# A change to a kernel

A Trainium2 kernel in raw Bass. Each change is traced through the code before it is run; then its result is given, and at the end why.

## The inputs

From the reference program:

~~~python
D_MODEL = 1024
BATCH = 1
SEQ = 512
DEPTH = 2
GRID_W = 64
CTX_LEN = 256
N_MIXERS = 4
HEAD_DIM = 64
ATTN_SCALE = HEAD_DIM ** -0.5
ROPE_THETA = 10000.0
NORM_EPS = 1e-6
Q_BLOCK = 128
N_MOD = 6
DA_HEADS = D_MODEL // (2 * HEAD_DIM)
NA_HEADS = D_MODEL // HEAD_DIM
NA_ROWS_MAX = 8
NA_COLS = 16
LRU_WIDTH = D_MODEL
LRU_BLOCK = 256
LRU_BLOCKS = LRU_WIDTH // LRU_BLOCK
LRU_CONV = 4
LRU_C = 8.0
GQA_Q_HEADS = D_MODEL // HEAD_DIM
GQA_KV_HEADS = GQA_Q_HEADS // 4
D_FF = 4 * D_MODEL
N_MIXERS_2 = 2
N_ATT_LAYERS = (DEPTH + 1) // 2
N_SSM_LAYERS = DEPTH // 2
ATT_HEADS = 16
ATT_KV_HEADS = 4
ATT_GROUP = ATT_HEADS // ATT_KV_HEADS
ATT_DIM = ATT_HEADS * HEAD_DIM
ATT_IN_DIM = ATT_DIM + 2 * ATT_KV_HEADS * HEAD_DIM
WINDOW = 128
BLOCK = 128
SPAN = BLOCK + 2 * WINDOW
ROPE_BASE = 10000.0
ROPE_AXIS_DIM = HEAD_DIM // 2
SSM_D_INNER = 2 * D_MODEL
SSM_HEAD_DIM = 64
SSM_HEADS = SSM_D_INNER // SSM_HEAD_DIM
SSM_GROUPS = 4
SSM_GROUP_HEADS = SSM_HEADS // SSM_GROUPS
def setup_inputs(seed=0):
    out = dict(first_inputs(seed))
    for name, value in second_inputs(seed + 1).items():
        if name != "x":
            out[name + "_2"] = value
    return out
def setup_inputs(seed=0):
    import zlib
    import numpy as np
    out = dict(_drawn_inputs(seed))
    spreads = {}
    factors = {'norm1_g': 8.0,
     'norm2_g': 4.361,
     'a_q_norm_g': 8.0,
     'a_k_norm_g': 8.0,
     'a_lambda_q1': 8.0,
     'a_lambda_k1': 8.0,
     'a_lambda_q2': 8.0,
     'a_lambda_k2': 8.0,
     'a_subln_g': 8.0,
     'b_q_norm_g': 8.0,
     'b_k_norm_g': 8.0,
     'b_rpb': 54.398,
     'ctx_2': 6.304,
     'c_ctx_2': 3.811,
     'b_mod_2': 3.087,
     'att_sink_2': 8.0,
     'ssm_conv_b_2': 8.0,
     'ssm_d_2': 8.0,
     'ssm_norm_g_2': 33.51}
    for name, (base, spread) in spreads.items():
        noise = np.random.default_rng([zlib.crc32(name.encode()), seed]).standard_normal(out[name].shape)
        drawn = base * np.exp(spread * noise) if base else spread * noise
        out[name] = jnp.asarray(drawn.astype(out[name].dtype))
    for name, factor in factors.items():
        out[name] = (out[name] * factor).astype(out[name].dtype)
    return out
~~~

## The kernel

This version passes the check below. Parts that the changes do not touch are left out, as marked.

~~~python
from contextlib import ExitStack, contextmanager
import numpy as np
import concourse.bass as bass
from concourse import mybir
P = 128
D = 1024
KD = D // P
LAT_TILES, CTX_TILES = 4, 2
TOK_TILES = LAT_TILES + CTX_TILES
N_LAT, N_CTX = LAT_TILES * P, CTX_TILES * P
N_TOK = N_LAT + N_CTX
GRID_W = 64
HEAD_DIM = 64
PAIRS = D // (2 * HEAD_DIM)
SLAB_K, SLAB_N = 4, 512
# ... lines 16 to 35 left out
class Sem:
    def __init__(self, handle, credit=0):
        self.h = handle
        self.n = credit
class Chain:
    def __init__(self, eng, sem, start=0):
        self.eng, self.sem, self.start, self.k = eng, sem, start, 0
# ... lines 43 to 48 left out
class Stream:
    def __init__(self, count, half):
        self.count, self.half = count, half
# ... lines 52 to 68 left out
def load_half(K, sp, g, h, src, first=False):
# ... lines 70 to 80 left out
def stream_loads(K, sp, stage, load_mod=None):
# ... lines 82 to 109 left out
def engines(K):
    if K.shared is not None:
        yield K.shared
    else:
        with K.nc.Block() as block:
            yield block
# ... lines 116 to 118 left out
        K.shared = block
        yield
        K.shared = None
        K.feed = None
class Feed:
    def __init__(self, lo, evacuated=None, operand=None):
        self.lo, self.evacuated, self.operand = lo, evacuated, operand
    def by_features(self, kk, k_tiles):
        return self.operand is not None and kk < k_tiles - SLAB_K
    def feature(self, K, pe, kk, j, nt):
# ... lines 129 to 134 left out
        if kk == 0 and j in (2, 4):
            self.operand.evacuated(K, pe, j // 2)
    def ready(self, K, pe, kk, k, j):
        if self.operand is not None:
            if j == 0:
                pe.wait_ge(K.feat_lo.h, self.lo + kk + k + 1)
        elif kk + k == 0:
            pe.wait_ge(K.feat_lo.h, self.lo + j + 1)
# ... lines 143 to 150 stand in the diff
        if len(self.classes) == 2:
            return K.bank[2 * k + c if k < 4 else 6 + c]
        return K.bank[(0, 2, 4, 5)[k] if k < 4 else 6 + k % 2]
    def evacuated(self, K, pe, k, c=None):
        pe.wait_ge(K.feat_done.h, self.ft0 + len(self.classes) * k + (len(self.classes) if c is None else c + 1))
# ... lines 156 to 166 stand in the diff
class Norm:
    def __init__(self, K, kind, tiles, out, rows=None, junk=None):
        self.kind, self.tiles, self.out = kind, tiles, out
        self.rows, self.loaded = rows, K.small_loaded.n
        self.n = len(tiles)
        self.added = None
        self.rooted = False
        self.junk = junk or K.relu_mlp[:, :, :]
        self.seen = self.scaled = 0
        self.ss0, self.sd0, self.rs0, self.nr0, self.ga0 = K.sums_done.n, K.std_done.n, K.rstd_done.n, K.normed.n, K.gained.n
        for s in (K.std_done, K.rstd_done, K.normed) + ((K.sums_done,) if kind == "layer" else ()):
            s.n += self.n
# ... lines 179 to 190 left out
    def normalise(self, K, dve):
# ... lines 192 to 194 left out
        dve.wait_ge(K.std_done.h, self.sd0 + j + 1)
        dve.reciprocal(K.rstd[:, t:t + 1], K.lnms[:, t:t + 1]).then_inc(K.rstd_done.h, 1)
        dve.wait_ge(K.rstd_done.h, self.rs0 + j + 1)
        if j == 0:
            dve.wait_ge(K.gained.h, self.ga0)
        if self.rows is not None:
            gain, bias = self.rows
# ... lines 202 to 222 left out
    def roots(self, K, act):
# ... lines 224 to 228 left out
        for j, t in enumerate(self.tiles):
# ... lines 230 to 237 left out
            link(act.activation(self.junk.rearrange("p a b -> p (a b)"), K.x[:, t, :], ACT.Square,
                                accum_out=K.ssum[:, t:t + 1]))
# ... lines 240 to 250 left out
class Affine:
    def __init__(self, K, src, tiles, gain, bias):
        self.src, self.tiles, self.gain, self.bias = src, tiles, gain, bias
        self.ga0, self.loaded, self.n, self.i = K.gained.n, K.small_loaded.n, len(tiles), 0
        K.gained.n += 2 * self.n
# ... lines 256 to 268 left out
    feed, K.feed = K.feed, None
# ... lines 270 to 274 left out
class Stage:
    def __init__(self, K, stream, next_stream, chunked=False, unrolled=False):
        self.g0, self.stream, self.next_stream = K.slabs, stream, next_stream
        self.chunked, self.unrolled = chunked, unrolled
        K.slabs += stream.count
        self.last, self.before_turns = next_stream is None, False
# ... lines 281 to 296 left out
def gemm_stage(K, stream, nxt, k_tiles, tiles, evacuate, evac_on, hi_t=None, lo_t=None, hold=False, norm=None, affine=None, behind=None, turning=None,
# ... lines 298 to 309 left out
    mm0, ev0 = K.mm_done.n, freed.n
# ... lines 311 to 410 left out
    K.held = st.g0 + stream.count if hold else None
# ... lines 412 to 424 left out
def mlp_stage(K, stream, nxt, tiles, mod=None, hold=False, norm=None):
# ... lines 426 to 429 left out
    mm0, re0, sq0, uh0, ul0, sc0 = (s.n for s in (K.mm_done, K.relu_done, K.sq_done, K.u_hi_done, K.u_lo_done, K.scaled))
# ... lines 431 to 440 left out
    def load_mod(sp, c, half, again=True):
# ... lines 442 to 472 left out
    with engines(K) as block:
# ... lines 474 to 550 left out
        def _(pe):
# ... lines 552 to 577 left out
            def chunk(c, fed):
# ... lines 579 to 618 left out
                for j, t in enumerate(tiles):
                    pe.wait_ge(K.scaled.h, sc0 + 2 * nt * c + j + 1)
# ... lines 621 to 630 left out
    K.held = st.g0 + 2 * chunks if hold and not st.last else None
# ... lines 632 to 641 left out
    if on_dve:
        K.mod_product.n += 2 * KD * chunks
        for s in (K.mod_turned, K.mod_summed):
# ... lines 645 to 651 stand in the diff
    tiles = TOK_TILES if ctx else LAT_TILES
    cols = tiles * P
    feat = feat or K.feat
# ... lines 655 to 664 stand in the diff
            dve.wait_ge(K.feat_done.h, ft0 + len(classes) * (k + 1))
            dve.tensor_copy(dst_hi[:, k, 0:cols], feat[:, k % 2, 0:cols]).then_inc(K.feat_hi.h, 1)
            dve.wait_ge(K.feat_hi.h, fh0 + k + 1)
            dve.tensor_tensor(dst_lo[:, k, 0:cols], feat[:, k % 2, 0:cols], dst_hi[:, k, 0:cols].bitcast(F32),
                              ALU.subtract).then_inc(K.feat_lo.h, 1)
            if pairs is not None and k + 2 < k_tiles:
                pairs.pair(K, dve, k + 2)
# ... lines 672 to 675 left out
    with engines(K) as block:
        if loads:
# ... lines 678 to 683 stand in the diff
        @block.vector
        def _(dve):
            if norm is not None:
                norm.rest(K, dve)
            lo_parts(dve)
        @block.scalar
# ... lines 690 to 700 stand in the diff
                for c, (cls, t0, n) in enumerate(classes):
                    act.wait_ge(K.turned.h, tr0 + len(classes) * k + c + 1)
                    if k >= 2:
                        act.wait_ge(K.feat_lo.h, fl0 + k - 1)
                    bank = operand.bank(K, k, c)
                    out = feat[:, k % 2, t0 * P:(t0 + n) * P]
                    if scale is None:
                        ins = act.activation(out, bank[:, 0:n * P], ACT.Copy)
                    else:
                        b = {} if bias is None else {"bias": bias(k, cls)}
                        ins = act.activation(out, bank[:, 0:n * P], ACT.Identity, scale=scale(k, cls), **b)
                    ins.then_inc(K.feat_done.h, 1)
                if held is not None and k == 5:
                    split_hi(K, act, held, 1)
            if affine is not None:
# ... lines 716 to 721 stand in the diff
                        pe.wait_ge(K.scaled.h, K.scaled.n)
                    gate_rows(K, pe, gate, cls)
            pe.wait_ge(K.added.h, K.scaled.n)
# ... lines 725 to 727 left out
            if norm is not None and pairs is None:
                pe.wait_ge(K.normed.h, norm.nr0 + tiles)
            for k in range(4 if feeds else k_tiles):
                operand.turn(K, pe, k)
# ... lines 732 to 740 left out
        K.feed = Feed(fl0, operand=operand) if late is None else LateFeed(fl0, operand, late, K.scale_done.n)
class Modulation:
    def __init__(self, layer, w, first=0):
        self.layer, self.w, self.first = layer, w.rearrange("(k p) n -> p k n", p=P), first
# ... lines 745 to 762 left out
class LateRows:
    BLOCKS = ((0, 2), (1, 3))
    def __init__(self, K, us0, ro0, mt0, ld0):
        self.us0, self.ro0, self.mt0, self.ld0 = us0, ro0, mt0, ld0
# ... lines 767 to 793 left out
class LateFeed(Feed):
    def __init__(self, lo, operand, late, summed):
        Feed.__init__(self, lo, operand=operand)
        self.late, self.summed = late, summed
# ... lines 798 to 822 left out
def start_stage(K, x, ctx, first, w_mod, groups, rpb, lambdas, norm):
# ... lines 824 to 831 left out
    late = LateRows(K, us0, ro0, mt0, ld0)
# ... lines 833 to 929 left out
    K.held = 0
# ... lines 931 to 937 left out
def gate_evacuations(K, act, mm0, classes, scale=1.0):
    for cls in range(classes):
        act.wait_ge(K.mm_done.h, mm0 + cls + 1)
        for half in range(2):
            act.activation(K.gate[:, cls, half * 512:(half + 1) * 512], K.bank[6 - 2 * cls + half][:, :], ACT.Copy, scale=scale)\
               .then_inc(K.gate_done.h, 1)
def scale_stage(K, part, gain_at=None, bias_at=None):
# ... lines 945 to 961 left out
class PairNorm:
    def __init__(self, K, src):
        self.src, self.n = src, PAIRS
        self.sd0, self.rs0, self.nr0 = K.std_done.n, K.rstd_done.n, K.normed.n
        K.std_done.n += 1
        K.rstd_done.n += 1
        K.normed.n += PAIRS
# ... lines 969 to 995 left out
def heads_gemm_stage(K, stream, nxt, parts, gains, rope=None, bias=False):
# ... lines 997 to 1000 left out
    loads = 2 + (2 if rope else 0)
# ... lines 1002 to 1004 left out
    class Part:
        def __init__(self, n0, n1, tiles, gain):
            self.n0, self.n1, self.tiles, self.gain, self.nt = n0, n1, tiles, gain, len(tiles)
            self.rotated = [t for t in tiles if rope and gain is not None and t < LAT_TILES]
            self.mm, self.ev = K.mm_done.n, K.evacuated.n
            self.sq, self.ss, self.rs, self.nm = K.sq_done.n, K.sums_done.n, K.rstd_done.n, K.normed.n
            self.sw, self.ro, self.dc, self.pc, self.sd = K.swapped.n, K.rotated.n, K.dve_chain.n, K.pool_chain.n, K.std_done.n
            slabs = n1 - n0
            K.mm_done.n += (self.nt - 1) * slabs
            K.evacuated.n += self.nt * slabs
            if gain is not None:
                for s in (K.sq_done, K.sums_done, K.std_done, K.rstd_done, K.normed, K.pool_chain):
                    s.n += self.nt * slabs
                for s in (K.swapped, K.rotated, K.dve_chain):
                    s.n += len(self.rotated) * slabs
    parts = [Part(*p) for p in parts]
    assert parts[-1].n1 == stream.count and not st.last
    with engines(K) as block:
# ... lines 1023 to 1071 left out
        def _(act):
            def root(p, n, j):
                i = (n - p.n0) * p.nt + j
                act.wait_ge(K.sums_done.h, i + (p.ss + 1))
                act.activation(K.head_ln[:, j % 2, 0:heads], K.head_ss[:, j % 2, 0:heads], ACT.Sqrt, bias=K.eps6[:, 0:1],
                               scale=1.0 / HEAD_DIM).then_inc(K.std_done.h, 1)
# ... lines 1078 to 1168 left out
    K.held = st.g0 + stream.count
class Turning:
    def __init__(self, K, widths):
        self.widths = widths
        self.ev0, self.sw0, self.ro0, self.dc0 = K.evacuated.n, K.swapped.n, K.rotated.n, K.tap_done.n
        n = LAT_TILES * len(widths)
        for s in (K.swapped, K.rotated, K.tap_done):
            s.n += n
# ... lines 1177 to 1180 left out
        cols = slice(n * SLAB_N, n * SLAB_N + w)
# ... lines 1182 to 1209 left out
    def __init__(self, pair, tile, keys, masks=None, unrotated=()):
        self.pair, self.tile, self.keys, self.masks, self.unrotated = pair, tile, keys, masks or {}, unrotated
        self.nk = len(keys)
        self.at = (0, self.nk)
# ... lines 1214 to 1236 left out
def turn_stage(K, items, loads=(), rounded=(), copies=(), bias=False):
    sm0, st0, sr0, sg0 = K.small_loaded.n, K.src_turned.n, [s.n for s in K.src_read], K.staged.n
    copied = len(items) - len(copies)
    (g_held, K.held), used = (K.held, None), 2 * K.slabs
# ... lines 1241 to 1314 left out
def attention_stage(K, units, q_of, k_of, values, out, diff=False, bias=False, sink=False, mod=None, squares=False, context=None):
    nc = K.nc
    N = len(units)
# ... lines 1318 to 1528 left out
            def finish(v):
                u = units[v]
                dve.wait_ge(K.o_done.h, at(K.o_done, v))
                if diff:
                    ins = dve.tensor_scalar(out(u.pair, u.tile), OB[:, 0:P], K.p_inv[:, v % 4, 0:1], None, ALU.mult)
                else:
                    link(dve.tensor_copy(K.inv_rows[:, :], OB[:, P:2 * P]))
                    ins = dve.tensor_tensor(out(u.pair, u.tile), OB[:, 0:P], K.inv_rows[:, :], ALU.mult)
                ins.then_inc(K.o_read.h, 1)
# ... lines 1538 to 1576 left out
def split_stage(K, src, tiles, gate, gate_scale=1.0):
    fh0, fl0, mm0 = K.feat_hi.n, K.feat_lo.n, K.mm_done.n
    classes = 2 if tiles > LAT_TILES else 1
# ... lines 1580 to 1602 left out
    K.feed = Feed(fl0, (K.gate_done.h, K.gate_done.n))
# ... lines 1604 to 1622 left out
GROUP_HEADS = 8
SSM_HEADS = SSM_GROUPS * GROUP_HEADS
GROUP_W = GROUP_HEADS * HEAD_DIM
# ... lines 1626 to 1644 left out
class Steps:
    def __init__(self, K):
        self.mm0, self.dv0, self.ac0, self.tr0, self.re0 = (s.n for s in (K.cb_done, K.sums_done, K.act_chain, K.turned, K.relu_done))
        self.H2 = 2 * SSM_HEADS
        K.relu_done.n += 1
        K.cb_done.n += 2
        K.turned.n += 1
        K.sums_done.n += 6
        K.act_chain.n += 4
# ... lines 1654 to 1684 left out
        act.activation(e, e, ACT.Exp, scale=-1.0).then_inc(K.act_chain.h, 1)
        act.wait_ge(K.act_chain.h, self.ac0 + 3)
        act.activation(e, e, ACT.Ln, bias=K.one[:, 0:1]).then_inc(K.act_chain.h, 1)
# ... lines 1688 to 1711 left out
def conv_stage(K, stream, nxt):
# ... lines 1713 to 1716 left out
    mm0, xw0, cv0, si0, bt0, br0 = (s.n for s in (K.mm_done, K.xt_written, K.conv_done, K.silu_done, K.back_done, K.back_read))
# ... lines 1718 to 1878 left out
class Update:
    def __init__(self, group, direction, tile, slot, first):
        self.g, self.d, self.tile, self.slot, self.first = group, direction, tile, slot, first
SLOTS = 2 * LAT_TILES
# ... lines 1883 to 1885 left out
READY = (2, 1, 3, 0)
B_ORDER = (4, 5, 0, 3, 1, 2)
B_AT = {t: i for i, t in enumerate(B_ORDER)}
def state_updates():
    context = lambda g, i, slot: Update(g, *CTX_ORDER[i], slot, i < 2)
    updates = [context(0, i, -1) for i in range(4)]
    for g in range(SSM_GROUPS):
        for j, (d, t) in enumerate(LAT_ORDER):
# ... lines 1894 to 1896 left out
            elif g + 1 < SSM_GROUPS:
                updates += [context(g + 1, 2 * (j - SLOTS + 2) + i, slot) for i in range(2)]
    return updates
def scan_loads(K, d_skip):
    with engines(K) as block:
        @block.sync
        def _(sp):
            sp.wait_ge(K.conv_done.h, K.conv_done.n)
            sp.wait_ge(K.silu_done.h, K.silu_done.n)
            sp.wait_ge(K.back_done.h, K.back_done.n)
            for out, src in ((K.d_skip[:, :], d_skip.partition_broadcast(P)), (K.tri[:, :, :], K.c_tri), (K.ones[:, :], K.c_ones),
# ... lines 1908 to 1913 stand in the diff
    N = G * SLOTS
    updates = state_updates()
    in_slot = lambda s: [k for k, u in enumerate(updates) if u.slot == s]
# ... lines 1917 to 1923 stand in the diff
    bc8 = lambda ap: ap.unsqueeze(2).to_broadcast([P, GH, HEAD_DIM])
    tri = [K.tri[:, 0, :], K.tri[:, 1, :]]
    cols = lambda t, g: K.x_tok[:, t, g * GROUP_W:(g + 1) * GROUP_W]
# ... lines 1927 to 1930 left out
    yd = lambda p: K.x_tok[:, LAT_TILES + p % 2, 0:GROUP_W]
    tile_at = lambda p: (p // LAT_TILES, READY[p % LAT_TILES])
# ... lines 1933 to 1943 stand in the diff
                sp.wait_ge(K.z_stored[j].h, K.z_stored[j].n)
            for p in range(G * LAT_TILES):
                g, t = tile_at(p)
                if g:
                    sp.wait_ge(*upto(K.ss_done, p - LAT_TILES + 1))
                sp.dma_start(K.z_g[:, t, :], K.z_dram[t * P:(t + 1) * P, g * GROUP_W:(g + 1) * GROUP_W]).then_inc(K.z_tile[t].h, 16)
        @block.gpsimd
        def _(pool):
            def scaled_for_state(k):
                u = updates[k]
                if k >= 4:
                    pool.wait_ge(*upto(K.st_done, k - 3))
                pool.tensor_tensor(view(K.xdts[:, k % 4, :]), view(cols(u.tile, u.g)), bc8(K.dts[:, at(u.d, u.tile, u.g):][:, 0:GH]),
                                   ALU.mult).then_inc(K.xdts_done.h, 1)
            def whole(p):
                g, t = tile_at(p)
                pool.wait_ge(*upto(K.yd_read, p + 1))
                pool.wait_ge(*upto(K.y_added, complete(p) + 1))
                pool.tensor_tensor(y_of(t, g), y_of(t, g), yd(p), ALU.add).then_inc(K.y_whole.h, 1)
# ... lines 1963 to 1968 left out
            for s in range(N):
                g, d, t = lat(s)
                first = s % SLOTS < LAT_TILES
                if first:
                    p = g * LAT_TILES + READY.index(t)
                    if g and t:
                        pool.wait_ge(*upto(K.y_done, p - LAT_TILES + 1))
                    elif g > 1:
                        pool.wait_ge(*upto(K.y_done, p - 2 * LAT_TILES + 1))
# ... lines 1978 to 1991 left out
        def _(pe):
# ... lines 1993 to 2057 left out
            for s in range(N):
# ... lines 2059 to 2071 left out
                if g + 1 < G:
                    if j == 1:
                        pe.wait_ge(*upto(K.cb_read, g + 1))
# ... lines 2075 to 2083 left out
        def _(act):
            def take_B(g, part, bank):
                n = (4, 2)[part]
                act.wait_ge(*upto(K.turned, 2 * g + part + 1))
                if g:
                    act.wait_ge(*upto(K.st_done, last_use(B_ORDER[4 * part:4 * part + 4], g - 1) + 1))
                act.activation(K.B_tok[:, 4 * part:4 * part + n, :].rearrange("p t n -> p (t n)"), bank[:, 0:n * P], ACT.Copy)\
                   .then_inc(K.b_read.h, 1)
            def decays(k):
# ... lines 2093 to 2096 left out
                for h in range(GH):
                    c = (d * LAT_TILES + t) * H32 + g * GH + h
                    ins = act.activation(K.decay[:, k % 3, h, :], K.bank[2 * (k % 2) + h // 4][:, h % 4 * P:(h % 4 + 1) * P], ACT.Exp,
# ... lines 2100 to 2111 stand in the diff
            act.preload_act_table_set(EXP)
            take_B(0, 0, K.bank[7])
# ... lines 2114 to 2118 left out
            first = (G - 1) * LAT_TILES
            for s in range(N):
# ... lines 2121 to 2123 left out
                elif s + 2 == N:
                    act.preload_act_table(ACT.Sqrt)
                    act.wait_ge(*upto(K.ss_done, first))
                    act.activation(K.y_std[:, 0:first], K.y_ss[:, 0:first], ACT.Sqrt, bias=K.eps5[:, 0:1], scale=1.0 / GROUP_W)\
                       .then_inc(K.std_done.h, 1)
                else:
                    act.wait_ge(*upto(K.rstd_done, 1))
                    for p in range(0, first // 2, 2):
                        scaled(p)
                if g + 1 < G and j in (2, 5):
                    take_B(g + 1, j // 4, K.bank[7])
                if j % 2:
                    p = s // 2
                    act.wait_ge(*upto(K.yd_done, s + 1))
                    if p >= 2:
                        act.wait_ge(*upto(K.y_whole, p - 1))
                    act.activation(yd(p), K.bank[4][:, :], ACT.Copy).then_inc(K.yd_read.h, 1)
                if s - 2 in whole_in:
# ... lines 2142 to 2155 stand in the diff
            def take_product(g, bank):
                dve.wait_ge(*upto(K.cb_done, g + 1))
                dve.tensor_copy(K.cbT[:, :, :].rearrange("p t n -> p (t n)"), bank[:, :]).then_inc(K.cb_read.h, 1)
                dve.wait_ge(*upto(K.cb_read, g + 1))
# ... lines 2160 to 2169 left out
            def update(k):
                u = updates[k]
                state = K.state[:, u.g % 2, u.d, :]
                if u.first:
                    dve.wait_ge(*upto(K.st_done, k + 1))
                    dve.tensor_copy(state, K.bank[6][:, :]).then_inc(K.state_done.h, 1)
                    return
                dve.wait_ge(*upto(K.state_done, last_before(k) + 1))
                c = TOT + at(u.d, u.tile, u.g)
                link(dve.tensor_tensor(view(state), view(state), bc8(K.cs_exp[:, c:c + GH]), ALU.mult))
                dve.wait_ge(*upto(K.st_done, k + 1))
                dve.tensor_tensor(state, state, K.bank[6][:, :], ALU.add).then_inc(K.state_done.h, 1)
# ... lines 2182 to 2191 stand in the diff
                    r = (2 * d + part) * LAT_TILES * GH
                    ins = dve.tensor_copy(K.a_twice[:, :, r:r + LAT_TILES * GH].rearrange("p g (t h) -> p g t h", h=GH),
# ... lines 2194 to 2229 left out
            for s in range(N):
# ... lines 2231 to 2235 left out
                dve.tensor_tensor(view(K.y_tmp[s % 2][:, :]), view(K.bank[5][:, :]), bc8(K.cs_exp[:, CS + at(d, t, g):][:, 0:GH]), ALU.mult)\
                   .then_inc(K.y_read.h, 1)
# ... lines 2238 to 2245 left out
                if s - 1 in whole_in:
                    finish(whole_in[s - 1])
                if j == 4 and g + 1 < G:
                    apart(g + 1)
                if s + 2 == N:
                    first = (G - 1) * LAT_TILES
                    dve.wait_ge(*upto(K.std_done, 1))
# ... lines 2253 to 2273 stand in the diff
def load_stage(K, pairs):
    sm0 = K.small_loaded.n
    with K.nc.Block() as block:
        @block.sync
        def _(sp):
            for out, src in pairs:
                sp.dma_start(out, src).then_inc(K.small_loaded.h, 16)
            sp.wait_ge(K.small_loaded.h, sm0 + 16 * len(pairs))
    K.small_loaded.n += 16 * len(pairs)
CREDIT = 8
R_BYTES = 84480
NORM1_AT, NORM2_AT, SUBLN_AT = 4 * KD, 6 * KD, 8 * KD
MIX_GAIN_AT, MIX_BIAS_AT, FF_GAIN_AT, FF_BIAS_AT = (8 * KD + 1 + n for n in (0, 2 * KD, 4 * KD, 5 * KD))
def program(nc, A, out):
    K = Kernel()
    K.nc = nc
    K.shared = K.feed = K.held = None
    with ExitStack() as ctx:
        def place(name, shape, offset, dtype=F32):
            return nc.alloc_sbuf_tensor_at(name, shape, dtype, offset=offset)
        top = -(-nc.sbuf_base // 32) * 32
        end = nc.sbuf_usable_end
        class Cursor:
            def __init__(self, at, end=end):
                self.at, self.end = at, end
            def put(self, name, shape, dtype=F32):
                tensor = place(name, shape, self.at, dtype)
                self.at += -(-4 * int(np.prod(shape[1:])) // 32) * 32
                assert self.at <= self.end, (name, self.at, self.end)
                return tensor
# ... lines 2304 to 2311 left out
        R = region(R_BYTES)
        X = region(tile_bytes)
        K.x = place("x", [P, TOK_TILES, D], X)
        c = Cursor(H)
        K.hT_hi = c.put("hT_hi", [P, KD, N_TOK], F32R)
        K.hT_lo = c.put("hT_lo", [P, KD, N_TOK], F32R)
        K.raw = [keep(f"raw{h}", [P, SLAB_K, SLAB_N]) for h in range(2)]
        K.w_hi = [keep(f"w_hi{h}", [P, SLAB_K, SLAB_N], F32R) for h in range(2)]
        K.w_lo = [keep(f"w_lo{h}", [P, SLAB_K, SLAB_N], F32R) for h in range(2)]
        K.ident = keep("ident", [P, P])
        K.modT_all = keep("modT_all", [P, 4 * 6 * KD, 2])
        K.vecs = keep("vecs", [P, 3 * P])
        K.cT = keep("cT", [P, 2, KD, 2])
        K.eps6 = keep("eps6", [P, 1])
        K.eps5 = keep("eps5", [P, 1])
        K.one = keep("one", [P, 1])
        K.eps_ln = keep("eps_ln", [P, 1])
        K.ssum = keep("ssum", [P, 8])
        K.lnms = keep("lnms", [P, 8])
        K.rstd = keep("rstd", [P, 8])
        K.mod_scale = keep("mod_scale", [P, KD, 2])
        K.mod_bias = place("mod_bias", [P, KD, 2], kept.at)
        K.pair_ss = place("pair_ss", [P, PAIRS, TOK_TILES], kept.at)
        K.head_ss = keep("head_ss", [P, 2, 32])
        K.pair_std = place("pair_std", [P, PAIRS, TOK_TILES], kept.at)
        K.head_ln = keep("head_ln", [P, 2, 32])
        K.head_rstd = keep("head_rstd", [P, 2, 32])
        K.neg_max = keep("neg_max", [P, 4, 2])
        K.p_sum = keep("p_sum", [P, 4, 2])
        K.p_inv = keep("p_inv", [P, 4, 2])
        K.sink_exp = keep("sink_exp", [P, 4, 2])
        K.ctx_min = keep("ctx_min", [P, 4, 2])
        K.mod_sum = keep("mod_sum", [P, 6, 2])
        K.lam_sum = keep("lam_sum", [P, 2])
        K.neg_lam = keep("neg_lam", [P, 1])
        K.sub_gain = keep("sub_gain", [P, 1])
        K.ln_stats = keep("ln_stats", [P, TOK_TILES, 2, 6])
        K.ln_mv = keep("ln_mv", [P, TOK_TILES, 2])
        qkv_end = R + TOK_TILES * 3 * D * 4
        c = Cursor(R, R + R_BYTES)
        K.mod_first = [c.put(f"mod_first{b}", [P, KD, SLAB_N]) for b in range(3)]
        c = Cursor(qkv_end, R + R_BYTES)
        K.vec_in = c.put("vec_in", [P, 3, P])
        K.cexp = c.put("cexp", [P, 4 * KD])
        K.first_rows = [c.put("first_rows0", [P, 2, SLAB_N]), place("first_rows1", [P, 2, SLAB_N], qkv_end + 4 * 2 * N_TOK)]
        assert c.at <= qkv_end + 4 * 2 * N_TOK
        K.xhat = place("xhat", [P, TOK_TILES, D], R + 4 * 2 * SLAB_N)
        K.xhat_far = place("xhat_far", [P, TOK_TILES, D], R + 48 * 1024)
        K.out_gain = place("out_gain", [P, D], qkv_end)
        K.out_bias = place("out_bias", [P, D], qkv_end + 4 * D)
        K.ff_gain = place("ff_gain", [P, D], R + 4 * 1024)
        K.ff_bias = place("ff_bias", [P, D], R + 8 * 1024)
        K.mix_gain = place("mix_gain", [P, D], R + 28 * 1024)
        K.mix_bias = place("mix_bias", [P, D], R + 36 * 1024)
        K.feat = place("feat", [P, 2, N_TOK], qkv_end)
        c = Cursor(R, R + R_BYTES)
        K.scaled_buf = c.put("scaled_buf", [P, 2, SLAB_N])
        K.uT_hi = c.put("uT_hi", [P, SLAB_K, N_TOK], F32R)
        K.uT_lo = c.put("uT_lo", [P, SLAB_K, N_TOK], F32R)
        K.relu_mlp = c.put("relu_mlp", [P, 2, SLAB_N])
        K.sq = c.put("sq", [P, 2, SLAB_N])
# ... lines 2373 to 2375 left out
        K.gate = c.put("gate", [P, 2, D])
        K.mod_wide = c.put("mod_wide", [P, KD, 6 * P])
        K.mod_row_wide = place("mod_row_wide", [P, 6 * P], c.at)
        K.mod_acc = c.put("mod_acc", [P, 2, 6 * P])
# ... lines 2380 to 2469 left out
        c = Cursor(R, R + R_BYTES)
        K.dt_w_hi = c.put("dt_w_hi", [P, KD, 2 * SSM_HEADS], F32R)
        K.dt_w_lo = c.put("dt_w_lo", [P, KD, 2 * SSM_HEADS], F32R)
        K.dtT = c.put("dtT", [2 * SSM_HEADS, N_TOK])
        c = Cursor(qkv_end + 4 * 2 * N_TOK, R + R_BYTES)
        K.dt_w = c.put("dt_w", [P, KD, 2 * SSM_HEADS])
        K.dt_bias = c.put("dt_bias", [P, 2 * SSM_HEADS])
        K.a_neg = c.put("a_neg", [P, 2 * SSM_HEADS])
        K.conv_rows = c.put("conv_rows", [P, P])
# ... lines 2479 to 2485 stand in the diff
        K.x_dram = nc.dram_tensor("x_rest", [N_LAT, D], F32).ap()
        K.rel_dram = nc.dram_tensor("rel_table_rest", [2 * PAIRS * (REL_ROWS + 2) * P], F32).ap()
        K.skewed = nc.dram_tensor("skewed_rest", [2 * PAIRS, 2, GRID_W, 2 * N_ROWS, GRID_W], F32).ap()
        K.z_dram = nc.dram_tensor("z_rest", [N_LAT, SSM_INNER], F32).ap()
        K.credited = []
        def sem(name, credit=CREDIT):
            s = Sem(ctx.enter_context(nc.semaphore(name)), credit)
            if credit:
                K.credited.append(s)
            return s
# ... lines 2496 to 2511 left out
        K.scaled = sem("scaled")
# ... lines 2513 to 2572 left out
        K.yd_read = sem("yd_read")
        K.yo_done = sem("yo_done")
        K.y_read = sem("y_read")
        K.st_done = sem("st_done")
# ... lines 2577 to 2582 stand in the diff
        K.scan_staged = sem("scan_staged")
        K.bd_done = sem("bd_done")
        K.y_added = sem("y_added")
        K.z_tile = [sem(f"z_tile{t}", 0) for t in range(LAT_TILES)]
        K.cb_done = sem("cb_done")
        K.cb_read = sem("cb_read")
        K.y_done = sem("y_done")
        K.ss_done = sem("ss_done")
# ... lines 2591 to 2606 left out
        def modulated(first_shift):
            return dict(scale=lambda k, cls: K.mod_scale[:, k, cls:cls + 1],
                        bias=lambda k, cls: K.modT[:, first_shift * KD + k, cls:cls + 1])
# ... lines 2610 to 2640 left out
        with together(K):
            clear_stage(K)
            late = start_stage(K, A["x"][0], A["ctx"][0], streams[0], A["w_mod"][0],
# ... lines 2644 to 2689 left out
            turn_stage(K, [turned_in_place(K.qkv2, t, h * 4 * P, -SCALE) for t in every for h in range(2)]
                       + [turned_in_place(K.roped, t, h * 4 * P, -SCALE) for t in latent for h in range(2)]
                       + [doubled_keys(t) for t in every], copies=[doubling(t) for t in every],
                       loads=[(K.sink_b[:, :], A["att_sink_2"][0].partition_broadcast(P)), (K.near_mask[:, :, :], A["const_near_mask"])],
# ... lines 2694 to 2720 left out
            operand_stage(K, x_at, KD, True, K.hT_hi, K.hT_lo, **normalised(), norm=norm)
            conv_stage(K, **next_streams())
            scan_loads(K, A["ssm_d_2"][0])
            gemm_stage(K, **next_streams(), k_tiles=KD, tiles=latent, evac_on="act", behind=K.xt_written,
# ... lines 2725 to 2733 stand in the diff
                          (K.mix_gain[:, :], A["ln_mix_g_2"][1]), (K.mix_bias[:, :], A["ln_mix_b_2"][1])), (K.turned.h, K.turned.n))
            affine = Affine(K, K.x, latent, K.ff_gain, K.ff_bias)
            norm = Norm(K, "layer", latent, K.xhat)
            gemm_stage(K, **next_streams(), k_tiles=16, tiles=latent, evacuate=gated, evac_on="dve", hi_t=K.yT_hi, lo_t=K.yT_lo,
                       hold=True, norm=norm, affine=affine)
            scale_stage(K, 4, MIX_GAIN_AT + KD, MIX_BIAS_AT + KD)
            operand_stage(K, xhat_at, KD, False, K.hT_hi, K.hT_lo, **normalised(), norm=norm, gate=5, gate_scale=1 / ALPHA,
# ... lines 2741 to 2775 left out
def kernel(**inputs):
# ... lines 2777 to 2782 left out
    for name in _INS:
        a = _np.ascontiguousarray(inputs[name])
        arrays[f"in_{name}"] = a
        A[name] = nc.dram_tensor(f"in_{name}", a.shape, _mybir.dt.from_np(a.dtype), kind="ExternalInput").ap()
    for name, a in constants().items():
        arrays[f"const_{name}"] = a
        A[f"const_{name}"] = nc.dram_tensor(f"const_{name}", a.shape, _mybir.dt.from_np(a.dtype), kind="ExternalInput").ap()
# ... lines 2790 to 2793 left out
~~~

## The check

Each version is built for the chip and then run in the instruction-level simulator with its race detector on. The run must end, and the outputs must be finite and agree with the reference within bounds. A version can fail by a data race, a semaphore race, a deadlock, NaN or inf, wrong values, a read of memory that it has not written, or a refusal by the build. The simulator fills memory that was never written with NaN and refuses most reads of bytes that still belong to an earlier tile.

## Change 1, to the kernel above

~~~diff
--- before.py
+++ after.py
@@ -143,8 +143,8 @@
             if j == 4:
                 pe.wait_ge(*self.evacuated)
 class Operand:
-    def __init__(self, K, src, k_tiles, classes, gate, pairs=None):
-        self.pairs = pairs
+    def __init__(self, K, src, k_tiles, classes, gate, pairs=None, scan=None):
+        self.pairs, self.scan = pairs, scan
         self.src, self.k_tiles, self.classes, self.gate = src, k_tiles, classes, gate
         self.ft0, self.ga0 = K.feat_done.n, K.gate_done.n
     def bank(self, K, k, c):
@@ -156,11 +156,15 @@
     def turn(self, K, pe, k):
         if self.pairs is not None:
             pe.wait_ge(K.normed.h, self.pairs.nr0 + k + 1)
+        if self.scan is not None:
+            self.scan.pe_group(pe, k)
         for c, (cls, t0, n) in enumerate(self.classes):
             if k >= 4:
                 self.evacuated(K, pe, k - (1 if len(self.classes) == 2 else 2), c)
-            elif self.gate and k >= 2:
+            elif self.gate and k >= 2 and self.scan is None:
                 pe.wait_ge(K.gate_done.h, self.ga0 + 2 * len(self.classes))
+            if self.scan is not None and k == 4:
+                pe.wait_ge(K.gate_done.h, self.ga0 + 2)
             for t in range(n):
                 mm = pe.transpose(self.bank(K, k, c)[:, t * P:(t + 1) * P], self.src(t0 + t, k), K.ident[:, :])
             mm.then_inc(K.turned.h, 1)
@@ -645,7 +649,7 @@
             s.n += 2 * chunks
         K.mod_loaded[1].n += 16 * chunks
 def operand_stage(K, src, k_tiles, ctx, dst_hi, dst_lo, scale=None, bias=None, norm=None, affine=None, feat=None, gate=None, gate_scale=1.0,
-                  loads=(), feeds=True, by_pairs=False, late=None):
+                  loads=(), feeds=True, by_pairs=False, late=None, scan=None):
     nc = K.nc
     sm0 = K.small_loaded.n
     classes = [(0, 0, LAT_TILES)] + ([(1, LAT_TILES, CTX_TILES)] if ctx else [])
@@ -655,10 +659,14 @@
     held, K.held = K.held, None
     scaled = K.scale_done.n
     pairs = norm if by_pairs else None
-    operand = Operand(K, src, k_tiles, classes, gate is not None, pairs)
+    operand = Operand(K, src, k_tiles, classes, gate is not None, pairs, scan)
     tr0, ft0, fh0, fl0, mm0 = (s.n for s in (K.turned, K.feat_done, K.feat_hi, K.feat_lo, K.mm_done))
     def lo_parts(dve):
         for k in range(k_tiles):
+            if scan is not None and k == 1:
+                scan.dve_last_gating(dve)
+            if scan is not None and k == 4:
+                scan.dve_last_group(dve)
             if late is not None and k == SLAB_K:
                 late.sums(K, dve, 1)
                 dve.wait_ge(K.rel_loaded.h, 32)
@@ -678,6 +686,8 @@
             @block.sync
             def _(sp):
                 sp.wait_ge(K.added.h, K.scaled.n)
+                if scan is not None:
+                    scan.sp_regions(sp)
                 for out, src in loads:
                     sp.dma_start(out, src).then_inc(K.small_loaded.h, 16)
                 sp.wait_ge(K.small_loaded.h, sm0 + 16 * len(loads))
@@ -690,11 +700,15 @@
         def _(act):
             if norm is not None:
                 norm.roots(K, act)
-            if gate is not None:
+            if gate is not None and scan is None:
                 act.wait_ge(K.scaled.h, K.scaled.n)
                 gate_evacuations(K, act, mm0, len(classes), gate_scale)
             act.wait_ge(K.scale_done.h, scaled)
             for k in range(k_tiles):
+                if scan is not None and k == 2:
+                    scan.act_gate(act)
+                    gate_evacuations(K, act, mm0, len(classes), gate_scale)
+                    scan.act_last_group(act)
                 if late is not None and k == SLAB_K:
                     late.copies(K, act, 1)
                     act.wait_ge(K.scale_done.h, scaled + 1)
@@ -716,6 +730,8 @@
                 act.wait_ge(K.gained.h, affine.ga0 + affine.n)
         @block.tensor
         def _(pe):
+            if scan is not None:
+                scan.pe_banks(pe)
             if gate is not None:
                 for cls in range(len(classes)):
                     if cls:
@@ -1908,6 +1924,10 @@
                              (K.order_mask[:, :, :], K.c_order_mask), (K.scan_sel[:, :, :], K.c_scan_sel)):
                 sp.dma_start(out, src).then_inc(K.small_loaded.h, 16)
     K.small_loaded.n += 80
+class ScanEnd:
+    def __init__(self, act_last_group, dve_last_gating, dve_last_group, pe_group, pe_banks, act_gate, sp_regions):
+        self.act_last_group, self.dve_last_gating, self.dve_last_group = act_last_group, dve_last_gating, dve_last_group
+        self.pe_group, self.pe_banks, self.act_gate, self.sp_regions = pe_group, pe_banks, act_gate, sp_regions
 def scan_stage(K):
     nc = K.nc
     GH, G, H32 = GROUP_HEADS, SSM_GROUPS, SSM_HEADS
@@ -1917,7 +1937,7 @@
     base = {s: s.n for s in (K.small_loaded, K.scan_staged, K.cs_done, K.cs_read, K.decay_done, K.dts_done, K.turned, K.b_read,
                              K.cb_done, K.cb_read, K.bd_done, K.bc_done, K.l_done, K.m_done, K.yd_done, K.yd_read, K.yo_done,
                              K.y_read, K.y_added, K.y_whole, K.xd_done, K.st_done, K.state_done, K.xdts_done, K.ln_done, K.y_done, K.ss_done,
-                             K.std_done, K.rstd_done)}
+                             K.std_done, K.rstd_done, K.scaled_act, K.scaled_dve)}
     z0 = [s.n for s in K.z_tile]
     upto = lambda s, count: (s.h, base[s] + count)
     view = lambda ap: ap.rearrange("p (h d) -> p h d", d=HEAD_DIM)
@@ -1933,11 +1953,59 @@
     complete = lambda p: p // LAT_TILES * SLOTS + LAT_TILES + p % LAT_TILES
     whole_in = {complete(p) + (p % LAT_TILES == LAT_TILES - 1): p for p in range(G * LAT_TILES)}
     y_of = lambda t, g: K.y[:, LAT_TILES if t == 0 and g % 2 else t, :]
+    def gated_by_z(dve, p):
+        g, t = tile_at(p)
+        dve.wait_ge(*upto(K.y_whole, p + 1))
+        dve.wait_ge(K.z_tile[t].h, z0[t] + 16 * (g + 1))
+        dve.tensor_tensor(cols(t, g), y_of(t, g), K.z_g[:, t, :], ALU.mult).then_inc(K.y_done.h, 1)
+    def squares_of(act, p):
+        g, t = tile_at(p)
+        act.wait_ge(*upto(K.y_done, p + 1))
+        act.activation(K.z_g[:, t, :], cols(t, g), ACT.Square, accum_out=K.y_ss[:, p:p + 1]).then_inc(K.ss_done.h, 1)
+    def scaled_by_scalar(act, p):
+        g, t = tile_at(p)
+        act.activation(cols(t, g), cols(t, g), ACT.Copy, scale=K.y_rstd[:, p:p + 1]).then_inc(K.scaled_act.h, 1)
+    def scaled_by_vector(dve, p):
+        g, t = tile_at(p)
+        dve.tensor_scalar(cols(t, g), cols(t, g), K.y_rstd[:, p:p + 1], None, ALU.mult).then_inc(K.scaled_dve.h, 1)
+    last = (G - 1) * LAT_TILES
+    def act_last_group(act):
+        squares_of(act, G * LAT_TILES - 1)
+        act.wait_ge(*upto(K.ss_done, G * LAT_TILES))
+        act.activation(K.y_std[:, last:], K.y_ss[:, last:], ACT.Sqrt, bias=K.eps5[:, 0:1], scale=1.0 / GROUP_W).then_inc(K.std_done.h, 1)
+        act.wait_ge(*upto(K.rstd_done, 2))
+        for p in range(last, G * LAT_TILES, 2):
+            scaled_by_scalar(act, p)
+    def dve_last_gating(dve):
+        gated_by_z(dve, G * LAT_TILES - 1)
+    def dve_last_group(dve):
+        dve.wait_ge(*upto(K.std_done, 2))
+        dve.reciprocal(K.y_rstd[:, last:], K.y_std[:, last:]).then_inc(K.rstd_done.h, 1)
+        dve.wait_ge(*upto(K.rstd_done, 2))
+        for p in range(last + 1, G * LAT_TILES, 2):
+            scaled_by_vector(dve, p)
+    def pe_group(pe, k):
+        if k == 2:
+            pe.wait_ge(*upto(K.yd_read, N // 2))
+        if k == 3:
+            pe.wait_ge(*upto(K.y_read, N))
+        if k % 4 == 0:
+            pe.wait_ge(*upto(K.scaled_act, k // 2 + 2))
+            pe.wait_ge(*upto(K.scaled_dve, k // 2 + 2))
+    def pe_banks(pe):
+        pe.wait_ge(*upto(K.state_done, len(updates)))
+        pe.wait_ge(*upto(K.cb_read, G))
+    def act_gate(act):
+        act.wait_ge(*upto(K.y_whole, G * LAT_TILES))
+    def sp_regions(sp):
+        sp.wait_ge(*upto(K.ss_done, G * LAT_TILES))
+        sp.wait_ge(*upto(K.st_done, len(updates)))
+    K.scan_end = ScanEnd(act_last_group, dve_last_gating, dve_last_group, pe_group, pe_banks, act_gate, sp_regions)
     def last_update(g, d, slot):
         return max(k for k, u in enumerate(updates) if u.g == g and u.d == d and u.slot < slot)
     def last_use(tiles, g):
         return max(k for k, u in enumerate(updates) if u.g == g and u.tile in tiles)
-    with nc.Block() as block:
+    with engines(K) as block:
         @block.sync
         def _(sp):
             for j in range(LAT_TILES):
@@ -2100,12 +2168,9 @@
                                          bias=K.cs_neg[:, c:c + 1])
                 ins.then_inc(K.l_done.h, 1)
             def squares(p):
-                g, t = tile_at(p)
-                act.wait_ge(*upto(K.y_done, p + 1))
-                act.activation(K.z_g[:, t, :], cols(t, g), ACT.Square, accum_out=K.y_ss[:, p:p + 1]).then_inc(K.ss_done.h, 1)
+                squares_of(act, p)
             def scaled(p):
-                g, t = tile_at(p)
-                return act.activation(cols(t, g), cols(t, g), ACT.Copy, scale=K.y_rstd[:, p:p + 1])
+                scaled_by_scalar(act, p)
             act.preload_act_table(ACT.Ln)
             act.wait_ge(*upto(K.ln_done, 1))
             act.activation(K.ln_dt[:, :, :], K.ln_dt[:, :, :], ACT.Ln).then_inc(K.ln_done.h, 1)
@@ -2142,14 +2207,7 @@
                     squares(whole_in[s - 2])
             for p in range(first // 2, first, 2):
                 scaled(p)
-            for p in range(first + 2, G * LAT_TILES):
-                squares(p)
-            act.wait_ge(*upto(K.ss_done, G * LAT_TILES))
-            act.activation(K.y_std[:, first:], K.y_ss[:, first:], ACT.Sqrt, bias=K.eps5[:, 0:1], scale=1.0 / GROUP_W)\
-               .then_inc(K.std_done.h, 1)
-            act.wait_ge(*upto(K.rstd_done, 2))
-            for p in range(first, G * LAT_TILES, 2):
-                scaled(p)
+            squares(G * LAT_TILES - 2)
         @block.vector
         def _(dve):
             link = Chain(dve, K.dve_chain)
@@ -2182,10 +2240,7 @@
             def last_before(k):
                 return max(i for i in range(k) if updates[i].g == updates[k].g and updates[i].d == updates[k].d)
             def finish(p):
-                g, t = tile_at(p)
-                dve.wait_ge(*upto(K.y_whole, p + 1))
-                dve.wait_ge(K.z_tile[t].h, z0[t] + 16 * (g + 1))
-                dve.tensor_tensor(cols(t, g), y_of(t, g), K.z_g[:, t, :], ALU.mult).then_inc(K.y_done.h, 1)
+                gated_by_z(dve, p)
             dve.tensor_scalar(K.ln_dt[:, :, :], K.dt[:, 0:LAT_TILES, :], LEAST_DT, None, ALU.max).then_inc(K.ln_done.h, 1)
             for d in range(2):
                 for part in range(2):
@@ -2253,21 +2308,14 @@
                     dve.reciprocal(K.y_rstd[:, 0:first], K.y_std[:, 0:first]).then_inc(K.rstd_done.h, 1)
             dve.wait_ge(*upto(K.rstd_done, 1))
             for p in range(1, first, 2):
-                g, t = tile_at(p)
-                dve.tensor_scalar(cols(t, g), cols(t, g), K.y_rstd[:, p:p + 1], None, ALU.mult)
-            finish(G * LAT_TILES - 1)
-            dve.wait_ge(*upto(K.std_done, 2))
-            dve.reciprocal(K.y_rstd[:, first:], K.y_std[:, first:]).then_inc(K.rstd_done.h, 1)
-            dve.wait_ge(*upto(K.rstd_done, 2))
-            for p in range(first + 1, G * LAT_TILES, 2):
-                g, t = tile_at(p)
-                dve.tensor_scalar(cols(t, g), cols(t, g), K.y_rstd[:, p:p + 1], None, ALU.mult)
+                scaled_by_vector(dve, p)
             K.dve_chain.n += link.k
     for s, count in ((K.scan_staged, 1), (K.cs_done, 2), (K.cs_read, 1), (K.decay_done, 1), (K.dts_done, 1),
                      (K.turned, 2 * G), (K.b_read, 2 * G), (K.cb_done, G), (K.cb_read, G), (K.bd_done, G), (K.bc_done, N), (K.l_done, N),
                      (K.m_done, N), (K.yd_done, N), (K.yd_read, N // 2), (K.yo_done, N), (K.y_read, N), (K.y_added, N), (K.xd_done, N // 2),
                      (K.st_done, len(updates)), (K.state_done, len(updates)), (K.xdts_done, len(updates)), (K.ln_done, 2), (K.y_whole, N // 2),
-                     (K.y_done, N // 2), (K.ss_done, N // 2), (K.std_done, 2), (K.rstd_done, 2)):
+                     (K.y_done, N // 2), (K.ss_done, N // 2), (K.std_done, 2), (K.rstd_done, 2),
+                     (K.scaled_act, N // 4), (K.scaled_dve, N // 4)):
         s.n += count
     for s in K.z_tile:
         s.n += 16 * G
@@ -2479,7 +2527,7 @@
         K.vec_rows = c.put("vec_rows", [P, P])
         c = Cursor(H)
         K.yT_hi = c.put("yT_hi", [P, 16, N_LAT], F32R)
-        K.y_feat = c.put("y_feat", [P, 2, N_TOK])
+        K.y_feat = place("y_feat", [P, 2, N_LAT], R + 44 * 1024)
         K.yT_lo = place("yT_lo", [P, 16, N_LAT], R + TOK_TILES * SSM_INNER * 4, F32R)
         K.psum = ctx.enter_context(nc.psum_tensor("psum", [P, 8, 512], F32))
         K.bank = [K.psum[:, b, :] for b in range(8)]
@@ -2577,6 +2625,8 @@
         K.state_done = sem("state_done")
         K.ln_done = sem("ln_done")
         K.y_whole = sem("y_whole")
+        K.scaled_act = sem("scaled_act")
+        K.scaled_dve = sem("scaled_dve")
         K.xdts_done = sem("xdts_done")
         K.xd_done = sem("xd_done")
         K.dts_done = sem("dts_done")
@@ -2725,9 +2775,9 @@
                        evacuate=lambda act, count, n, t, bank, j: silu_store_out(K, act, count, n, t, bank, j))
         for s in K.z_stored:
             s.n += 16 * 4
-        scan_stage(K)
         with together(K):
-            operand_stage(K, lambda t, k: K.x_tok[:, t, k * P:(k + 1) * P], 16, False, K.yT_hi, K.yT_lo,
+            scan_stage(K)
+            operand_stage(K, lambda t, k: K.x_tok[:, t, k * P:(k + 1) * P], 16, False, K.yT_hi, K.yT_lo, scan=K.scan_end,
                           scale=lambda k, cls: K.vec_cols[:, 32 + k:33 + k], feat=K.y_feat, gate=2, gate_scale=1 / ALPHA,
                           loads=[(K.x[:, 0:LAT_TILES, :], K.x_dram.rearrange("(t p) n -> p t n", p=P))])
             row_loads(K, ((K.ff_gain[:, :], A["ln_ff_g_2"][0]), (K.ff_bias[:, :], A["ln_ff_b_2"][0]),
~~~

### Trace

1. The hunks in order.
 - `Operand.__init__`: stores `scan`.
 - `Operand.turn`: adds `scan.pe_group(pe, k)`. The `gate_done` wait for k >= 2 goes when a scan is given, and k == 4 waits for `gate_done` ga0+2. Banks 0, 2, 4, 5, 6, 7.
 - `operand_stage` signature and `Operand(...)`: pass `scan`.
 - `lo_parts` (Vector): `dve_last_gating` at k == 1, `dve_last_group` at k == 4.
 - sync: `sp_regions` before the loads into `K.x`.
 - scalar: gate evacuation moves to k == 2, followed by `act_last_group`.
 - tensor: `pe_banks` before `gate_rows`.
 - `ScanEnd`, `base` with two more semaphores, and the helper closures in `scan_stage`; its block becomes `engines(K)`.
 - Scan scalar tail: shortened to `squares(14)`. Scan vector tail: last gating, second reciprocal and last scalings removed.
 - Counts: `scaled_act`, `scaled_dve` each N // 4 = 8.
 - `y_feat`: moves from H to R + 45056, now [P, 2, 512].
 - Two new semaphores; `scan_stage(K)` goes inside `together(K)` and its hooks reach `operand_stage`.

2. Counts of the new semaphores. G = 4, SLOTS = 8, N = 32, so p runs 0..15 and `first` = `last` = 12. Scalar scales 0, 2, 4 in the loop, 6, 8, 10 in `for p in range(first // 2, first, 2)`, then 12 and 14 in `act_last_group`: 8. Vector scales 1, 3, ..., 11 (six), then 13 and 15: 8. Both match N // 4. `pe_group` waits for k // 2 + 2: k = 0 needs 2, k = 4 needs 4, k = 8 needs 6, k = 12 needs 8. Feature tile k lies in group k // 4, with two even and two odd p per group, so each threshold covers exactly the columns transposed. This agrees.

3. Are the squares still complete? `whole_in` maps slots 28, 29, 30, 32 to p = 12, 13, 14, 15. Scalar's `if s - 2 in whole_in` reaches s - 2 = 29 at s = 31, hence p = 12 and 13; `squares(G * LAT_TILES - 2)` takes 14 and `act_last_group` takes 15. Vector's `if s - 1 in whole_in` reaches 30, hence p = 14, and `dve_last_gating` takes 15. `y_done` and `ss_done` each total 16 = N // 2. Closed.

4. PSUM banks. Does `turn(0)` overwrite something a scan reader still needs? `pe_banks` waits for every `state_done` (Vector's reads of bank 6) and for `cb_read` G (Vector's read of the product). `gate_rows` fills banks 6 and 7, as `gate_evacuations` reads `K.bank[6 - 2 * cls + half]`. Turn k = 2 uses bank 4 after `yd_read` 16; k = 3 uses bank 5 after `y_read` 32. Turn k = 4 uses bank 6 after `gate_done` ga0+2, and k = 5 follows it for bank 7. Banks 0 to 3 hold the decay inputs; the Tensor waits that lead to the last products (lines 1993 to 2057) are left out, so that part is not settled by printed lines. The Trainium skill's PSUM page makes a same bank and quadrant access by two engines an error, so those waits would matter.

5. `y_feat` bytes: 2 * 512 * 4 = 4096, so R+45056 to R+49152. `yT_lo` starts at R + 6 * 2048 * 4 = R+49152 and ends at R+81920, under 84480. No overlap between them. If `x_tok` fills R to R+49152, `y_feat` lies on tile 5, columns 1024 to 2047, the context values of groups 2 and 3. Pool reads these in `scaled_for_state`; each such read precedes a state matmul and its `state_done`, and `pe_banks` waits for all of them before any transpose that Scalar copies into `y_feat`. `yd(p)` uses only columns 0 to 511. Closed for `y_feat`. The places of `K.y`, `z_g` and `y_std` are left out, so the overlap of the K.x load with `y_std` cannot be judged.

6. Scalar's order inside the shared block. After the scan it ends with `squares(14)`. In `operand_stage`, k = 0 and k = 1 wait for `turned`, copy banks 0 and 2 into `feat` and increment `feat_done` to ft0+1 and ft0+2. At k = 2, before the wait and activation of feature 2, it runs `scan.act_gate(act)`, `gate_evacuations(...)`, `scan.act_last_group(act)`.

7. Can k = 2 get as far as the gate? `act_gate` needs `y_whole` 16, which Pool produces after `yd_read` 16 and `y_added`; the former comes from Scalar's finished scan loop, the latter from scan work. `mm_done` mm0+1 comes from `gate_rows`, issued after `pe_banks`. Neither depends on later Scalar work in the printed lines. `gate_done` rises by 2.

8. `act_last_group` starts with `squares_of(act, 15)`, waiting for `y_done` 16. Vector issues that gating at k == 1 of `lo_parts`, after feature 0, whose `feat_done` ft0+1 is available. Its own wait is `z_tile[t]` at 16 * 4; that DMA waits for `ss_done` p - 3 = 12 at most. The square completes, `ss_done` reaches 16, the Sqrt takes `std_done` to base+2.

9. The next Scalar line is `act.wait_ge(*upto(K.rstd_done, 2))`. Who makes the second increment? `rstd_done` receives one from the reciprocal over `0:first` in the scan and one from `dve.reciprocal(K.y_rstd[:, last:], ...)` in `dve_last_group`. The count `(K.rstd_done, 2)` confirms two in all, and the removed tail held the old second one.

10. When does Vector issue it? `if scan is not None and k == 4: scan.dve_last_group(dve)`, so after iterations 1, 2 and 3. Iteration 1 waits for `feat_done` ft0+2, which Scalar has given. Iteration 2 executes `dve.wait_ge(K.feat_done.h, ft0 + len(classes) * (k + 1))` with one class: ft0+3.

11. Who raises `feat_done` to ft0+3? Only `ins.then_inc(K.feat_done.h, 1)` of Scalar's iteration k = 2, and that comes after `act_last_group` in the same stream. Scalar waits for `rstd_done` base+2, which Vector issues after passing `feat_done` ft0+3, which Scalar issues after its wait. The cycle is closed.

12. Could the initial credit of 8 open it? `Sem.n` starts at that credit, `ft0` is `K.feat_done.n` and `base` holds `s.n`, so waits are relative to the counters. A semaphore value lagging its counter would only make waits harder. With every scan increment counted, `rstd_done` stops at base+1. No `norm` is passed to this operand stage, so no other reciprocal adds to it. The credit does not help.

13. Does another engine escape? Scalar and Vector are strict FIFO per the Trainium skill's tensor engine page, so nothing behind either wait can go first. Tensor can turn k = 2 and 3; turn k = 4 then waits for `evacuated(K, pe, 2, 0)`, which is `feat_done` ft0+3, and stops too. Sync may finish the K.x load, since `ss_done` 16 is reached. `row_loads` waits for the full `turned` and stops.

14. Remaining places. Operand legality: new calls are moved copies of former ones with an increment; `tensor_scalar` with a [P, 1] scalar and `activation` with a per-partition scale stay legal. `K.scan_end` is assigned before `scan=K.scan_end` is evaluated. No build refusal is visible.

15. Weighing: the PSUM and placement questions of steps 4 and 5 rest on unseen lines and are only possible. The wait cycle of step 11 holds on every schedule, from printed lines alone. The forecast is that the run stops with Scalar at `rstd_done` base+2 and Vector at `feat_done` ft0+3: a deadlock.

Verdict before the run: it deadlocks (chance of passing: 2 in 100).

### Result

The version deadlocked.

~~~text
DeadlockException: Deadlock detected!
simulate(): machine quiescent with 19 timeline(s) still parked — deadlock:
  core 0 I-23523: parked on SemWait { wait: SyncWait { sync_type: semaphore, id: 131, ant_name: Some("feat_done"), wait_mode: sem_ge_imm, wait_value: Some(131), wait_reg: None }, receive_overhead_ns: 7 }
  core 0 I-23599: parked on SemWait { wait: SyncWait { sync_type: semaphore, id: 137, ant_name: Some("rstd_done"), wait_mode: sem_ge_imm, wait_value: Some(89), wait_reg: None }, receive_overhead_ns: 8 }
[cut]
~~~

## Trying a fix

Step 11 found it: the message's `rstd_done` wait for 89 fits Scalar's base+2, and `feat_done` for 131 fits Vector's ft0+3. The listing is cut. With Scalar's `act_last_group` kept at k == 2, Vector must supply the second reciprocal before waiting for feature 2, so `dve_last_group` belongs at k == 2.

~~~diff
--- before.py
+++ after.py
@@ -666,5 +666,5 @@
             if scan is not None and k == 1:
                 scan.dve_last_gating(dve)
-            if scan is not None and k == 4:
+            if scan is not None and k == 2:
                 scan.dve_last_group(dve)
             if late is not None and k == SLAB_K:
~~~

At k == 2 Vector has already issued the last gating and needs only `std_done` base+2, which Scalar gives without feature 2. The reciprocal then frees Scalar, whose feature 2 frees Vector. All counts and placements stay as they were. The risk is a fault hidden by the deadlock: the `K.x` load follows `ss_done` rather than the last scaling, and the place of `y_std` is left out. That seems less likely than a pass. Chance of passing: 85 in 100.

The patched version passed the check.

The run confirms that issuing the second reciprocal before Vector's wait for feature 2 removes the cycle, and that no other fault shows up in the simulator; the patched version was not run on a chip. The patch cures the fault and keeps the splice. It gives up having Vector take features 2 and 3 before the last group's reciprocal and odd scalings. The `K.x` load's order against `y_std` was not tested alone.

## Why change 1 failed

The deciding rule, from the code, is that each queue's wait needs an increment placed behind the other's wait. Before the change, Vector's second reciprocal stood at the end of the scan's own block, ahead of every feature wait of `operand_stage`. The Trainium skill gives Scalar and Vector strict FIFO queues, so a chip would hang too (not run).

The trace in hindsight. Steps 9 to 11 decided it, and step 13 adds that Tensor's turn 4 is held by the same missing feature count. Recounted: eight increments each for `scaled_act` and `scaled_dve`, sixteen squares, `y_feat` from R+45056 to R+49152.

Step 4 left banks 0 to 3 open on omitted Tensor lines, and step 5 assumed where `x_tok` starts and left the `K.x` load against `y_std` open. The patched version keeps those lines, so the simulator met no fault there; for a chip this settles nothing.

To carry over. When the tail of one stage is spliced into another stage's loops on two engines, write both streams out by iteration and check that no cross-engine wait needs an increment that the other engine issues behind a wait which itself needs, directly or through further engines, something issued behind the first wait.
